# A change to a kernel

A Trainium2 kernel in Tile for eight cores. Each change is traced through the code before it is run; then its result is given, and at the end why.

## The inputs

From the reference program:

~~~python
D_MODEL = 2048
BATCH = 1
SEQ = 512
DEPTH = 1
HEAD_DIM = 128
ROPE_THETA = 10000.0
BLOCK = 128
A_PATTERNS = ((128, 1), (512, 4), (2048, 16))
A_HEADS_PER_GROUP = 4
A_GROUPS = len(A_PATTERNS)
A_HEADS = A_HEADS_PER_GROUP * A_GROUPS
A_QKV = A_HEADS * HEAD_DIM
A_OUT = A_HEADS_PER_GROUP * HEAD_DIM
B_Q_HEADS = 8
B_KV_HEADS = 2
B_GROUP = B_Q_HEADS // B_KV_HEADS
B_WINDOW = 128
B_Q = B_Q_HEADS * HEAD_DIM
B_KV = B_KV_HEADS * HEAD_DIM
IN_COLS = 3 * A_QKV + B_Q + 2 * B_KV + 2 * D_MODEL
PEER_HEADS = 8
PEER_QDIM = 256
PEER_HALF = PEER_QDIM // 2
N_KEYS = 128
N_EXPERTS = N_KEYS * N_KEYS
PEER_TOPK = 16
PEER_CHUNK = 128
PLE_DIM = 256
LN_EPS = 1e-5
DN_ALPHA = (2 * DEPTH) ** 0.25
DN_BETA = (8 * DEPTH) ** -0.25
kernel_name = "hybrid_dilated_swa_peer_deepnorm"
_drawn_inputs = setup_float32
def setup_float32(seed: int = 0) -> dict:
    key = jax.random.key(0)
    ks = jax.random.split(key, 18)
    f = jnp.float32
    def nrm(k, shape, scale):
        return jax.random.normal(k, shape, f) * scale
    return {
        "x": nrm(ks[0], (BATCH, SEQ, D_MODEL), 1.0),
        "p": nrm(ks[1], (DEPTH, BATCH, SEQ, PLE_DIM), 1.0),
        "w_in": nrm(ks[2], (DEPTH, D_MODEL, IN_COLS), D_MODEL ** -0.5),
        "sinks": nrm(ks[3], (DEPTH, B_Q_HEADS), 0.5),
        "w_branch_a": nrm(ks[4], (DEPTH, A_OUT, D_MODEL), A_OUT ** -0.5),
        "w_branch_b": nrm(ks[5], (DEPTH, B_Q, D_MODEL), B_Q ** -0.5),
        "w_out": nrm(ks[6], (DEPTH, D_MODEL, D_MODEL), DN_BETA * D_MODEL ** -0.5),
        "ln1_g": 1.0 + nrm(ks[7], (DEPTH, D_MODEL), 0.02),
        "ln1_b": nrm(ks[8], (DEPTH, D_MODEL), 0.02),
        "peer_wq": nrm(ks[9], (DEPTH, D_MODEL, PEER_HEADS * PEER_QDIM), D_MODEL ** -0.5),
        "peer_subkeys": nrm(ks[10], (DEPTH, PEER_HEADS, 2, N_KEYS, PEER_HALF), PEER_HALF ** -0.5),
        "peer_u": nrm(ks[11], (DEPTH, N_EXPERTS, D_MODEL), D_MODEL ** -0.5),
        "peer_v": nrm(ks[12], (DEPTH, N_EXPERTS, D_MODEL), DN_BETA * PEER_HEADS ** -0.5),
        "ple_gate": nrm(ks[13], (DEPTH, D_MODEL, D_MODEL), D_MODEL ** -0.5),
        "ple_proj": nrm(ks[14], (DEPTH, PLE_DIM, D_MODEL), DN_BETA * PLE_DIM ** -0.5),
        "ln2_g": 1.0 + nrm(ks[15], (DEPTH, D_MODEL), 0.02),
        "ln2_b": nrm(ks[16], (DEPTH, D_MODEL), 0.02),
    }
def setup_float32(seed=0):
    import zlib
    import numpy as np
    out = dict(_drawn_inputs(seed))
    spreads = {}
    factors = {'sinks': 8.0, 'ln2_g': 2.748, 'ln2_b': 2.901}
    for name, (base, spread) in spreads.items():
        noise = np.random.default_rng([zlib.crc32(name.encode()), seed]).standard_normal(out[name].shape)
        drawn = base * np.exp(spread * noise) if base else spread * noise
        out[name] = __import__('jax').numpy.asarray(drawn.astype(out[name].dtype))
    for name, factor in factors.items():
        out[name] = (out[name] * factor).astype(out[name].dtype)
    return out
def setup_inputs():
    return {k: jnp.asarray(v).astype(jnp.bfloat16) for k, v in setup_float32(0).items()}
~~~

## The kernel

This version passes the check below. Parts that the changes do not touch are left out, as marked.

~~~python
import numpy as np
import concourse.bass as bass
import concourse.tile as tile
from concourse import mybir
from concourse.kernels.custom_comms import mesh
BF = mybir.dt.bfloat16
F32 = mybir.dt.float32
U32 = mybir.dt.uint32
ALU = mybir.AluOpType
ACTF = mybir.ActivationFunctionType
AX = mybir.AxisListType
RG = [list(range(8))]
# ... lines 13 to 29 left out
def _tables():
    inv = 1.0 / (10000.0 ** (np.arange(0, 128, 2, dtype=np.float32) / np.float32(128)))
    tau = np.arange(512)
    nat = 2 * (tau % 256) + tau // 256
    ang = nat.astype(np.float32)[None, :] * inv.astype(np.float32)[:, None]
    c, s = np.cos(ang), np.sin(ang)
    rope = np.stack([np.concatenate([c, c], 0), np.concatenate([s, -s], 0)]).astype(np.float32)
    i = np.arange(128)
    blk = np.arange(128)
    off = 2 * (blk % 64) + blk // 64
# ... lines 40 to 46 stand in the diff
        g1o, g2o = dd % 2 == 0, dd % 8 == 0
        ok = [g0(0), g0(1), g1d, g2d, g0(-1), g0(0), g0(1), g1o, g1d, g2o, g2d]
        ma[p] = np.where(np.concatenate(ok, 1), 0.0, NEG)
    dq = off[:, None] - off[None, :]
    mb = np.where(np.concatenate([(dq + 128 >= 0) & (dq + 128 <= 127), (dq >= 0)], 1), 0.0, NEG)
# ... lines 52 to 58 stand in the diff
    import ml_dtypes
# ... lines 60 to 66 stand in the diff
    pid = nc.partition_id()
    par = pid % 2
    slot = pid // 2
    kvh = pid // 4
    x_d = ins["x"][0]
# ... lines 72 to 85 stand in the diff
                    nc.scalar.mul(out, in_, scale)
            else:
                if scale is None:
                    nc.vector.tensor_copy(out, in_)
# ... lines 90 to 96 stand in the diff
            return ps.tile([128, 8, 128], BF, name="auxt", tag="aux", bufs=2)
        def utr():
            return ps.tile([128, 8, 128], BF, name="utr", tag="utr", bufs=2)
        def b4(shape, dt, name):
            return blk.tile(shape, dt, name=name, tag="blk")
# ... lines 102 to 108 stand in the diff
            mesh.tile_mesh_allgather_device(tc, out, in_, "R p f -> S p R f", replica_groups=RG)
        with tc.manual_schedule(engines={mybir.EngineType.PE}):
            clock = [0.0]
            later = []
            def after(delay, cost, fn):
                later.append((clock[0] + delay, len(later), cost, fn))
            def due(limit):
                while True:
# ... lines 117 to 123 left out
            def pe(cost, fn, arrive=0.0):
                due(max(clock[0], arrive))
                clock[0] = max(clock[0], arrive)
                fn()
                clock[0] += cost
            fillers = []
            def fill():
                while any(e is not None for e in later):
                    nxt = min(e[0] for e in later if e is not None)
                    if nxt <= clock[0] or not fillers:
                        due(max(nxt, clock[0]))
                    else:
# ... lines 136 to 154 stand in the diff
                for h in range(2):
                    t = b4([128, 8, 256], BF, "wpair")
# ... lines 157 to 165 stand in the diff
            nc.scalar.dma_start(out=snk_b[:], in_=ins["sinks"][0:1, :].to_broadcast([128, 1]))
            ma = b4([128, 1408], BF, "ma")
            nc.scalar.dma_start(out=ma[:], in_=ma_d[bass.ds(par, 1), :, :].rearrange("a p t -> p (a t)"))
# ... lines 169 to 183 stand in the diff
                nc.sync.dma_start(out=lnr[n * 16:(n + 1) * 16, :], in_=ins[nm][0].rearrange("(c p) -> c p", p=128))
            wba = wk.tile([128, 4, 256], BF, name="wba", tag="ra")
            nc.sync.dma_start(out=wba[:], in_=ins["w_branch_a"][0].rearrange("(k p) c -> p k c", p=128))
            wbb = b4([128, 8, 256], BF, "wbb")
            nc.sync.dma_start(out=wbb[:], in_=ins["w_branch_b"][0].rearrange("(k p) c -> p k c", p=128))
            wo = []
            for k in range(2):
                t = b4([128, 2048], BF, "wo")
                nc.sync.dma_start(out=t[:], in_=ins["w_out"][0][k * 128:(k + 1) * 128, :])
                wo.append(t)
            xT = [t8([128, 8, 512], BF, "xT") for _ in range(2)]
            def x_block(tb):
                for h in range(2):
                    t = utr()
                    for k in range(8):
                        nc.tensor.transpose(t[:, k, :], xr[tb][:, (h * 8 + k) * 128:(h * 8 + k + 1) * 128], ident)
                    ov = xT[h][:].rearrange("p k (a m) -> p k a m", a=2)[:, :, :, tb * 64:(tb + 1) * 64]
                    evac(ov, t[:].rearrange("p k (m a) -> p k a m", a=2))
# ... lines 202 to 277 stand in the diff
                if kind == "b":
                    nc.scalar.activation(mx[:, 3:4], snk[:, 1:2], ACTF.Exp, bias=mx[:, 1:2])
                    nc.vector.tensor_tensor(mx[:, 2:3], mx[:, 2:3], mx[:, 3:4], ALU.add)
                nc.vector.reciprocal(mx[:, 2:3], mx[:, 2:3])
                def second():
                    t = auxt()
                    for m in range(n):
                        nc.tensor.transpose(t[:, m, :], pb[:, m * 128:(m + 1) * 128], ident)
                    pt = sm2([128, 7, 128], BF, "pt")
                    evac(pt[:, 0:n, :], t[:, 0:n, :])
                    def third():
# ... lines 289 to 295 stand in the diff
                            nc.tensor.transpose(t2[:, 0, :], ob[:], ident)
                            nc.scalar.copy(dst, t2[:, 0, :] if kind == "a" else t2[:, 0, :].rearrange("p (a m) -> p a m", a=2))
                            if done is not None:
                                done()
                        after(0.6 + n * 0.07, 0.07, fourth)
                    after(0.6 + n * 0.18, n * 0.07, third)
                after(1.2 + n * 0.35, n * 0.07, second)
            osA = cst.tile([128, 256], BF, name="osA")
            osB = cst.tile([128, 512], BF, name="osB")
            orA = b4([128, 8, 256], BF, "orA")
            orB = t8([128, 8, 512], BF, "orB")
            ob_v = osB[:].rearrange("p (a m) -> p a m", a=2)
# ... lines 308 to 336 stand in the diff
                st = [0]
                def part():
                    for k in range(st[0], st[0] + 4):
                        nc.tensor.matmul(q[:], gw[n](k, c), xall(k), start=k == 0, stop=k == 15)
                    st[0] += 4
                    if st[0] == 16:
                        nc.scalar.activation(sg[:, n * 2 + c, :], q[:], ACTF.Tanh, scale=0.5)
# ... lines 344 to 357 left out
            def tables():
# ... lines 359 to 362 left out
                for c in range(2):
                    nc.tensor.transpose(t[:, c, :], sk[:, c, :], ident)
                nc.scalar.copy(skT[:], t[:, 0:2, :])
            def p_table():
                t = utr()
                for tb in range(4):
                    for h in range(2):
                        nc.tensor.transpose(t[:, h * 4 + tb, :], pr[:, tb, h * 128:(h + 1) * 128], ident)
                for c in range(2):
# ... lines 372 to 396 stand in the diff
                    for c in range(16):
                        nc.tensor.matmul(st[:, 0:2 * n], ones, cat[:, c, :, :], start=c == 0, stop=c == 15)
                    mv = wk.tile([128, 3, n], F32, name="mv", tag="mv")
                    nc.vector.tensor_copy(mv[:, 0:2, :], st[:, 0:2 * n].rearrange("p (a t) -> p a t", a=2))
                    nc.vector.tensor_tensor(mv[:, 2, :], mv[:, 0, :], mv[:, 0, :], ALU.mult)
                    nc.vector.scalar_tensor_tensor(mv[:, 1, :], mv[:, 1, :], 1e-5, mv[:, 2, :], ALU.add, ALU.subtract)
                    nc.scalar.activation(mv[:, 1, :], mv[:, 1, :], ACTF.Sqrt)
                    nc.vector.reciprocal(mv[:, 1, :], mv[:, 1, :])
                    shp = [128, 16, n]
                    nc.vector.tensor_tensor(y, y, mv[:, 0:1, :].to_broadcast(shp), ALU.subtract)
                    nc.vector.tensor_tensor(y, y, mv[:, 1:2, :].to_broadcast(shp), ALU.mult)
# ... lines 408 to 414 stand in the diff
            sgv = sg[:].rearrange("p n (r t) -> p n r t", r=8)
            def branch(h, c, mg):
                hs = slice(h * 32, (h + 1) * 32)
                y = mm()
                for i in range(8):
                    nc.tensor.matmul(y[:, 256:512], wbb[:, i, c * 128:(c + 1) * 128],
                                     orB[:, i, :].rearrange("p (r t) -> p r t", r=8)[:, :, hs], start=i == 0, stop=i == 7)
                for j in range(4):
                    nc.tensor.matmul(y[:, 0:256], wba[:, j, c * 128:(c + 1) * 128], oA[:, j, :, hs], start=j == 0, stop=j == 3)
                m1 = wk.tile([128, 2, 256], BF, name="m1", tag="m1")
# ... lines 425 to 435 left out
            def mixed(h, mr):
                hs = slice(h * 32, (h + 1) * 32)
                q = aux()
                for r in range(8):
                    nc.tensor.matmul(q[:], ident, mr[:, r, :], start=r == 0, stop=r == 7)
                y = h1f[:, :, hs]
                nc.vector.scalar_tensor_tensor(y, xm[:, :, hs], ALPHA, q[:].rearrange("p (c t) -> p c t", c=16), ALU.mult, ALU.add)
                h1s = wk.tile([128, 16, 32], BF, name="h1s", tag="h1s", bufs=1)
                def cont():
# ... lines 445 to 451 stand in the diff
            tv = cst.tile([128, 4, 2, 16], F32, name="tv")
            ti = cst.tile([128, 4, 2, 16], U32, name="ti")
            bv = cst.tile([128, 4, 16], F32, name="bv")
            bi = cst.tile([128, 4, 16], U32, name="bi")
            gs = cst.tile([128, 4, 2], F32, name="gs")
            pk = cst.tile([128, 4, 3, 16], BF, name="pk")
            ksend = cst.tile([16, 3, 512], BF, name="ksend")
# ... lines 459 to 466 left out
            def queries(h):
                qT = sm2([128, 2, 256], BF, "qT")
                q = mm()
                for c in range(2):
                    for k in range(16):
                        nc.tensor.matmul(q[:, c * 256:(c + 1) * 256], wq(k, c), hk(h, k), start=k == 0, stop=k == 15)
                nc.scalar.copy(qT[:], q[:].rearrange("p (c t) -> p c t", c=2))
                after(4.2 + 1.0, 0.3, lambda: scores(h, qT))
            def scores(h, qT):
# ... lines 476 to 507 left out
                eq = wk.tile([128, 2, 32, 16], F32, name="eq", tag="w4", bufs=3)
                for c in range(2):
                    nc.vector.tensor_tensor(eq[:, c], abf[:, c, :].unsqueeze(2).to_broadcast([128, 32, 16]),
                                            iota16.unsqueeze(1).to_broadcast([128, 32, 16]), ALU.is_equal)
                    eqv = eq[:, c].rearrange("p (b k) a -> p b k a", b=2)
                    nc.vector.tensor_tensor(eqv, eqv, tif[:, :, c, :].unsqueeze(2).to_broadcast([128, 2, 16, 16]), ALU.mult)
# ... lines 514 to 520 stand in the diff
                    for c in range(3):
                        nc.tensor.transpose(t[0:16, c * 2 + tl, :], pk[:, h * 2 + tl, c, :], ident)
                nc.vector.tensor_copy(ksend[:, :, h * 256:(h + 1) * 256], t[0:16, 0:6, :].rearrange("p (c b) t -> p c (b t)", c=3))
                kr = wk.tile([128, 3, 32], BF, name="kr", tag="kr")
# ... lines 525 to 531 stand in the diff
                    nc.vector.tensor_tensor(oh[:, c], kr[:, c:c + 1, t0:t0 + 8].to_broadcast([128, 128, 8]), iota8, ALU.is_equal)
                nc.vector.tensor_tensor(oh[:, 0], oh[:, 0], kr[:, 2:3, t0:t0 + 8].to_broadcast([128, 128, 8]), ALU.mult)
                for e in range(2):
                    q = aux()
# ... lines 536 to 542 stand in the diff
                    gr[h] = g
                    for fn in on_gate[h]:
                        fn()
            def embed(c, pls):
                q = mm()
# ... lines 548 to 559 left out
            def embed_add(h, pls):
                plr = sm2([128, 8, 64], BF, "plr")
                a2a(plr[:], pls[h][:].rearrange("p s c t -> p s (c t)"))
                v = h1f[:, :, h * 32:(h + 1) * 32]
                nc.vector.scalar_tensor_tensor(v, v, 2.0 * ALPHA, plr[:].rearrange("p s (c t) -> p (s c) t", c=2), ALU.mult, ALU.add)
            on_gate = [[], []]
            def weigh(h, ec, gl):
# ... lines 567 to 579 stand in the diff
                        on_gate[h].append(lambda h=h: weigh(h, ec, gl))
                    else:
                        weigh(h, ec, gl)
            for h in range(2):
                mg = wk.tile([128, 2, 256], BF, name="mg", tag="mg")
                ms = t8([128, 8, 16, 32], BF, "ms")
                mr = t8([128, 8, 512], BF, "mr")
                if h == 0:
                    fill()
                for c in range(2):
                    pe(1.6, lambda c=c: branch(h, c, mg))
                pe(1.1, fillers.pop(0)[1])
# ... lines 592 to 598 stand in the diff
            while hT[1] is None:
                nxt = min(e[0] for e in later if e is not None)
                if fillers and nxt > clock[0]:
                    cost, fn = fillers.pop(0)
                    fn()
# ... lines 604 to 610 stand in the diff
            pls = [wk.tile([128, 8, 2, 32], BF, name="pls", tag="m1") for _ in range(2)]
            due(max(hready, clock[0]))
            for c in range(2):
# ... lines 614 to 626 stand in the diff
                q = mm()
                for ci in range(4):
                    c = c4 * 4 + ci
                    for ec in range(16):
                        nc.tensor.matmul(q[:, ci * 128:(ci + 1) * 128], vt[ec][:, c * 128:(c + 1) * 128],
                                         gr[b // 2][:, :, ec, bs], start=ec == 0, stop=ec == 15)
                evac(snd[:, :, c4 * 4:(c4 + 1) * 4, :], q[:].rearrange("p (c s i) -> p s c i", c=4, s=8))
            def finish_block(b, rcv):
                q = aux()
                for r in range(8):
                    nc.tensor.matmul(q[:, 0:256], ident, rcv[:, r, :], start=r == 0, stop=r == 7)
                y2 = wk.tile([128, 16, 16], F32, name="y2", tag="mg")
                nc.vector.scalar_tensor_tensor(y2[:], h1f[:, :, b * 16:(b + 1) * 16], 0.5, q[:, 0:256].rearrange("p (c i) -> p c i", c=16), ALU.mult, ALU.add)
                h2 = wk.tile([128, 16, 16], BF, name="h2", tag="h2")
# ... lines 641 to 647 stand in the diff
                fo = wk.tile([128, 2048], BF, name="fo", tag="w4", bufs=3)
                for h in range(2):
                    t = utr()
                    for c in range(8):
                        nc.tensor.transpose(t[:, c, :], frv[:, :, h * 8 + c], ident)
                    evac(fo[:, h * 1024:(h + 1) * 1024], t[:].rearrange("p c d -> p (c d)"))
                nc.sync.dma_start(out=o_v[b, 0], in_=fo[0:64, :])
                nc.scalar.dma_start(out=o_v[b, 1], in_=fo[64:128, :])
            for b in range(4):
                snd = wk.tile([128, 8, 16, 16], BF, name="snd", tag="w4", bufs=3)
                for c4 in range(4):
# ... lines 659 to 663 stand in the diff
~~~

## The check

Each version is built for the chip and then run in the instruction-level simulator with its race detector on. The run must end, and the outputs must be finite and agree with the reference within bounds. A version can fail by a data race, a semaphore race, a deadlock, NaN or inf, wrong values, a read of memory that it has not written, or a refusal by the build. The simulator fills memory that was never written with NaN and refuses most reads of bytes that still belong to an earlier tile. Tile gives a tile its slot at its first write; tiles of one tag take their slots in the order in which the code first writes them, while other ready work may be reordered; a deadlock over slots is found when the kernel is built.

## Change 1, to the kernel above

~~~diff
--- before.py
+++ after.py
@@ -40,7 +40,7 @@
     ma = np.zeros((2, 128, 1408), np.float32)
     for p in range(2):
         def g0(rel):
-            d = (2 * i + p)[:, None] - (128 * rel + off)[None, :]
+            d = (2 * i + p)[:, None] - (128 * rel + 2 * (blk % 64) + np.where(blk < 64, p, 1 - p))[None, :]
             return (d >= 0) & (d <= 128)
         dd = i[:, None] - i[None, :]
         g1d, g2d = (dd >= 0) & (dd % 2 == 0), (dd >= 0) & (dd % 8 == 0)
@@ -52,7 +52,7 @@
     ident = np.eye(128, dtype=np.float32)
     swap = np.roll(ident, 64, axis=0)
     ones = np.full((128, 128), 1.0 / 2048, np.float32)
-    iota = np.tile(np.repeat(np.arange(128, dtype=np.float32), 8)[None, :], (128, 1))
+    iota = np.tile(np.arange(128, dtype=np.float32)[None, :], (128, 1))
     return rope, ma, mb.astype(np.float32), np.concatenate([ident, swap, ones, iota], 1)
 def kernel(tc, ins, outs):
     from contextlib import ExitStack
@@ -60,7 +60,7 @@
     nc = tc.nc
     bf = ml_dtypes.bfloat16
     rope_np, ma_np, mb_np, c_np = _tables()
-    rope_d = nc.inline_tensor(rope_np, name="rope_tab")
+    rope_d = nc.inline_tensor(rope_np.astype(bf), name="rope_tab")
     ma_d = nc.inline_tensor(ma_np.astype(bf), name="mask_a")
     mb_d = nc.inline_tensor(mb_np.astype(bf), name="mask_b")
     c_d = nc.inline_tensor(c_np.astype(bf), name="consts")
@@ -72,14 +72,14 @@
     w_d = ins["w_in"][0]
     with ExitStack() as es:
         cst = es.enter_context(tc.tile_pool(name="cst", bufs=1))
-        blk = es.enter_context(tc.tile_pool(name="blk", bufs=19))
+        blk = es.enter_context(tc.tile_pool(name="blk", bufs=20))
         b8 = es.enter_context(tc.tile_pool(name="b8", bufs=6))
         wk = es.enter_context(tc.tile_pool(name="wk", bufs=2))
         ps = es.enter_context(tc.tile_pool(name="ps", bufs=2, space=bass.MemoryType.PSUM))
         flip = [0]
-        def evac(out, in_, scale=None):
+        def evac(out, in_, scale=None, act=False):
             flip[0] += 1
-            if flip[0] % 2:
+            if act or flip[0] % 2:
                 if scale is None:
                     nc.scalar.copy(out, in_)
                 else:
@@ -90,7 +90,7 @@
                 else:
                     nc.vector.tensor_scalar(out, in_, scale, None, ALU.mult)
         def mm():
-            return ps.tile([128, 512], F32, name="mm", tag="mm", bufs=2)
+            return ps.tile([128, 512], F32, name="mm", tag="mm", bufs=4)
         def aux():
             return ps.tile([128, 512], F32, name="aux", tag="aux", bufs=2)
         def auxt():
@@ -102,7 +102,7 @@
         def t8(shape, dt, name):
             return b8.tile(shape, dt, name=name, tag="b8")
         def sm2(shape, dt, name):
-            return wk.tile(shape, dt, name=name, tag="t2", bufs=5)
+            return wk.tile(shape, dt, name=name, tag="t2", bufs=6)
         def a2a(out, in_):
             mesh.tile_mesh_alltoall_device(tc, out, in_, replica_groups=RG)
         def ag(out, in_):
@@ -136,19 +136,26 @@
                         cost, fn = fillers.pop(0)
                         fn()
                         clock[0] += cost
-            cc = cst.tile([128, 1408], BF, name="cc")
+            cc = cst.tile([128, 512], BF, name="cc")
             nc.scalar.dma_start(out=cc[:], in_=c_d[:, :])
-            ident, swap, ones = (cc[:, i * 128:(i + 1) * 128] for i in range(3))
-            iota8 = cc[:, 384:1408].rearrange("p (i t) -> p i t", t=8)
+            ident, swap, ones, iota = (cc[:, i * 128:(i + 1) * 128] for i in range(4))
             xr = []
             for tb in range(4):
                 t = b4([128, 2048], BF, "xr")
                 nc.sync.dma_start(out=t[:], in_=x_d[tb * 128:(tb + 1) * 128, :])
                 xr.append(t)
+            wqd = []
+            v = w_d[:, bass.ds(pid * 512, 512)].rearrange("(k p) c -> p k c", p=128)
+            for h in range(4):
+                t = b4([128, 4, 512], BF, "wqd")
+                nc.sync.dma_start(out=t[:], in_=v[:, h * 4:(h + 1) * 4, :])
+                wqd.append(t)
             def load_mat(col):
                 t = b4([128, 16, 128], BF, "wm")
                 nc.sync.dma_start(out=t[:], in_=w_d[:, bass.ds(col, 128)].rearrange("(k p) c -> p k c", p=128))
                 return t
+            w_sn = load_mat(4096 + pid * 128 + kvh * 1024)
+            w_qB = load_mat(4608 + pid * 128)
             def load_pair(dram):
                 res = []
                 v = dram.rearrange("(k p) c -> p k c", p=128)
@@ -157,9 +164,10 @@
                     nc.sync.dma_start(out=t[:], in_=v[:, h * 8:(h + 1) * 8, :])
                     res.append(t)
                 return lambda k, c: res[k // 8][:, k % 8, c * 128:(c + 1) * 128]
-            rp = t8([128, 2, 768], F32, "rp")
+            rp = b4([128, 2, 1024], BF, "rp")
             nc.scalar.dma_start(out=rp[:, :, 0:512], in_=rope_d[:, :, :].rearrange("a p t -> p a t"))
             nc.scalar.dma_start(out=rp[:, :, 512:768], in_=rope_d[:, :, bass.ds(par * 256, 256)].rearrange("a p t -> p a t"))
+            nc.scalar.dma_start(out=rp[:, :, 768:1024], in_=rope_d[:, :, bass.ds(256 - par * 256, 256)].rearrange("a p t -> p a t"))
             mb = cst.tile([128, 256], BF, name="mb")
             nc.scalar.dma_start(out=mb[:], in_=mb_d[:, :])
             snk_b = cst.tile([128, 1], BF, name="snk_b")
@@ -169,15 +177,6 @@
             snk = cst.tile([128, 2], F32, name="snk")
             nc.vector.tensor_scalar(snk[:, 0:1], snk_b[:], 1.0 / SCALE, None, ALU.mult)
             nc.vector.tensor_copy(snk[:, 1:2], snk_b[:])
-            wm = {}
-            order = [("kB", 5632 + kvh * 128), ("vB", 5888 + kvh * 128), ("qB", 4608 + pid * 128)]
-            for g in range(3):
-                col = g * 512 + slot * 128
-                order += [(f"kA{g}", 1536 + col), (f"vA{g}", 3072 + col), (f"qA{g}", col)]
-            arrive = {}
-            for i, (nm, col) in enumerate(order):
-                wm[nm] = load_mat(col)
-                arrive[nm] = 12.0 + 3.25 * i
             gw = [load_pair(w_d[:, bass.ds(6144 + n * 2048 + pid * 256, 256)]) for n in range(2)]
             lnr = cst.tile([64, 128], BF, name="lnr")
             for n, nm in enumerate(("ln1_g", "ln1_b", "ln2_g", "ln2_b")):
@@ -202,76 +201,110 @@
             for tb in range(4):
                 pe(1.1, lambda tb=tb: x_block(tb), 4.5 + 1.7 * tb)
             xm = cst.tile([128, 16, 64], BF, name="xm")
-            xo = t8([128, 16, 256], BF, "xo")
-            for h in range(2):
-                nc.vector.tensor_copy(xo[:, h * 8:(h + 1) * 8, :], xT[h][:, :, bass.ds(par * 256, 256)])
             for h in range(2):
                 nc.vector.tensor_copy(xm[:, h * 8:(h + 1) * 8, :], xT[h][:, :, bass.ds(pid * 64, 64)])
+            iot = cst.tile([128, 128, 8], BF, name="iot")
+            nc.vector.tensor_copy(iot[:], iota.unsqueeze(2).to_broadcast([128, 128, 8]))
+            iota8 = iot[:]
             def xall(k):
                 return xT[k // 8][:, k % 8, :]
-            def to_blocks(dst, src):
-                nc.scalar.copy(dst.rearrange("p (b a m) -> p a b m", b=4, a=2), src.rearrange("p (a b m) -> p a b m", b=4, a=2))
-            def project(w, own):
-                n = 256 if own else 512
+            zs = t8([128, 8, 512], BF, "zs")
+            zr = t8([128, 8, 512], BF, "zr")
+            zsn = cst.tile([128, 512], BF, name="zsn")
+            zrn = t8([128, 8, 512], BF, "zrn")
+            def quad(j):
                 q = mm()
                 for k in range(16):
-                    nc.tensor.matmul(q[:, 0:n], w[:, k, :], xo[:, k, :] if own else xall(k), start=k == 0, stop=k == 15)
-                return q
-            def roped(nm, own):
-                n = 256 if own else 512
-                tab = rp[:, :, 512:768] if own else rp[:, :, 0:512]
-                o = cst.tile([128, n], BF, name=nm)
-                def first():
-                    q = project(wm[nm], own)
-                    a = wk.tile([128, 2, 512], BF, name="ra", tag="ra")
-                    nc.vector.tensor_tensor(a[:, 0, 0:n], q[:, 0:n], tab[:, 0, :], ALU.mult)
-                    nc.vector.tensor_tensor(a[:, 1, 0:n], q[:, 0:n], tab[:, 1, :], ALU.mult)
-                    def second():
+                    nc.tensor.matmul(q[:], wqd[k // 4][:, k % 4, j * 128:(j + 1) * 128], xall(k), start=k == 0, stop=k == 15)
+                nc.scalar.copy(zs[:, 2 * j, :], q[:])
+                nc.vector.tensor_copy(zs[:, 2 * j + 1, 0:256], q[:, 256:512])
+                nc.vector.tensor_copy(zs[:, 2 * j + 1, 256:512], q[:, 0:256])
+            def single(w, dst):
+                q = mm()
+                for k in range(16):
+                    nc.tensor.matmul(q[:], w[:, k, :], xall(k), start=k == 0, stop=k == 15)
+                nc.scalar.copy(dst, q[:])
+            zq = cst.tile([128, 512], BF, name="zq")
+            for j in range(4):
+                pe(4.2, lambda j=j: quad(j), 11.0 + 2.0 * j)
+            a2a(zr[:], zs[:])
+            pe(4.2, lambda: single(w_sn, zsn[:]), 19.0)
+            ag(zrn[:], zsn[:])
+            pe(4.2, lambda: single(w_qB, zq[:]), 22.0)
+            def blocks(ap):
+                return ap.rearrange("p (b a m) -> p a b m", b=4, a=2)
+            def halves(ap):
+                return ap.rearrange("p (a b m) -> p a b m", a=2, b=4)
+            def roped(src, tab, dst, in_blocks):
+                n, w = src.shape[1], src.shape[2]
+                a = wk.tile([128, 2, 768], BF, name="ra", tag="ra")
+                for e in range(2):
+                    nc.vector.tensor_tensor(a[:, e, 0:n * w].rearrange("p (n w) -> p n w", n=n), src,
+                                            tab[:, e:e + 1, :].to_broadcast([128, n, w]), ALU.mult)
+                def second():
+                    for c0 in range(0, n * w, 512):
+                        m = min(512, n * w - c0)
                         r = aux()
-                        nc.tensor.matmul(r[:, 0:n], ident, a[:, 0, 0:n], start=True, stop=False)
-                        nc.tensor.matmul(r[:, 0:n], swap, a[:, 1, 0:n], start=False, stop=True)
-                        if own:
-                            nc.scalar.copy(o[:], r[:, 0:n])
+                        nc.tensor.matmul(r[:, 0:m], ident, a[:, 0, c0:c0 + m], start=True, stop=False)
+                        nc.tensor.matmul(r[:, 0:m], swap, a[:, 1, c0:c0 + m], start=False, stop=True)
+                        if in_blocks:
+                            nc.scalar.copy(blocks(dst), halves(r[:]))
                         else:
-                            to_blocks(o[:], r[:])
-                    after(n * 0.0082 + 1.6, n * 0.001, second)
-                pe(n * 0.0082, first, arrive[nm])
-                return o
-            def values(nm, own):
-                nb = 2 if own else 4
-                o = cst.tile([128, nb, 128], BF, name=nm)
-                if own:
-                    def first():
-                        q = mm()
-                        for b in range(nb):
-                            for k in range(16):
-                                nc.tensor.matmul(q[:, b * 128:(b + 1) * 128], xo[:, k, b * 128:(b + 1) * 128], wm[nm][:, k, :], start=k == 0, stop=k == 15)
-                        nc.scalar.copy(o[:], q[:, 0:nb * 128].rearrange("p (b c) -> p b c", b=nb))
-                    pe(2.1, first, arrive[nm])
-                    return o
-                def first():
-                    q = project(wm[nm], False)
-                    v_ = sm2([128, 512], BF, "v_")
-                    to_blocks(v_[:], q[:])
-                    def second():
-                        t = auxt()
-                        for b in range(4):
-                            nc.tensor.transpose(t[:, b, :], v_[:, b * 128:(b + 1) * 128], ident)
-                        nc.scalar.copy(o[:], t[:, 0:4, :])
-                    after(4.2 + 1.0, 0.3, second)
-                pe(4.2, first, arrive[nm])
-                return o
+                            nc.scalar.copy(dst[:, c0:c0 + m], r[:, 0:m])
+                after(1.3, n * w * 0.001, second)
+            def tokens_major(src, n, o):
+                t = auxt()
+                for b in range(n):
+                    nc.tensor.transpose(t[:, b, :], src[:, b * 128:(b + 1) * 128], ident)
+                nc.scalar.copy(o[:], t[:, 0:n, :])
+            tab_t, tab_o, tab_ox = rp[:, :, 0:512], rp[:, :, 512:768], rp[:, :, 512:1024]
+            qB = cst.tile([128, 512], BF, name="qB")
+            kB = cst.tile([128, 512], BF, name="kB")
+            vB = cst.tile([128, 4, 128], BF, name="vB")
+            qAt = cst.tile([128, 768], BF, name="qAt")
+            kA0 = cst.tile([128, 512], BF, name="kA0")
+            kA12 = cst.tile([128, 512], BF, name="kA12")
+            vA0 = cst.tile([128, 4, 128], BF, name="vA0")
+            vA1 = cst.tile([128, 2, 128], BF, name="vA1")
+            vA2 = cst.tile([128, 2, 128], BF, name="vA2")
+            zf = zrn[:].rearrange("p r t -> p (r t)")
+            def consume_a():
+                roped(zr[:, 3:4, :], tab_ox, kA0[:], True)
+                roped(zr[:, 0:3, 0:256], tab_o, qAt[:], False)
+                roped(zr[:, 4:6, 0:256], tab_o, kA12[:], False)
+                v_ = sm2([128, 512], BF, "v_")
+                nc.vector.tensor_copy(blocks(v_[:]), halves(zr[:, 6, :]))
+                after(1.5, 0.3, lambda: tokens_major(v_[:], 4, vA0))
+                after(0.5, 0.15, lambda: tokens_major(zr[:, 7, 0:256], 2, vA1))
+            def consume_b():
+                roped(zq[:].unsqueeze(1), tab_t, qB[:], True)
+                kz = sm2([128, 512], BF, "kz")
+                nc.vector.tensor_copy(kz[:], zf[:, bass.ds(2048 + kvh * 512, 512)])
+                roped(kz[:].unsqueeze(1), tab_t, kB[:], True)
+                v_ = sm2([128, 512], BF, "v_")
+                vz = sm2([128, 512], BF, "vz")
+                nc.vector.tensor_copy(vz[:], zf[:, bass.ds(3072 + kvh * 512, 512)])
+                nc.vector.tensor_copy(blocks(v_[:]), halves(vz[:]))
+                after(2.5, 0.3, lambda: tokens_major(v_[:], 4, vB))
+                v2 = sm2([128, 256], BF, "v2")
+                nc.vector.tensor_copy(v2[:], zf[:, bass.ds(pid * 256, 256)])
+                after(2.5, 0.15, lambda: tokens_major(v2[:], 2, vA2))
             def nat(t, b):
                 return t[:, b * 128:(b + 1) * 128]
             def attend(kind, pieces, mask, init, dst, done=None):
                 n = len(pieces)
                 w = n * 128
-                s = ps.tile([128, 1024], F32, name="s", tag="s", bufs=1)
-                for m, (ql, kr, _) in enumerate(pieces):
-                    nc.tensor.matmul(s[:, m * 128:(m + 1) * 128], ql, kr, start=True, stop=True)
                 sm = wk.tile([128, 896], F32, name="sm", tag="w4", bufs=3)
-                mx = wk.tile([128, 4], F32, name="mx", tag="mx")
-                nc.vector.tensor_tensor_reduce(sm[:, 0:w], s[:, 0:w], mask, 1.0, init, ALU.add, ALU.max, mx[:, 0:1])
+                mx = wk.tile([128, 5], F32, name="mx", tag="mx", bufs=6)
+                for c0 in range(0, n, 4):
+                    s = mm()
+                    m1 = min(n, c0 + 4)
+                    for m in range(c0, m1):
+                        nc.tensor.matmul(s[:, (m - c0) * 128:(m - c0 + 1) * 128], pieces[m][0], pieces[m][1], start=True, stop=True)
+                    last = m1 == n
+                    sl = slice(c0 * 128, m1 * 128)
+                    nc.vector.tensor_tensor_reduce(sm[:, sl], s[:, 0:(m1 - c0) * 128], mask[:, sl], 1.0, init if c0 == 0 else mx[:, 4:5],
+                                                   ALU.add, ALU.max, mx[:, 0:1] if last else mx[:, 4:5])
                 nc.vector.tensor_scalar(mx[:, 1:2], mx[:, 0:1], -SCALE, None, ALU.mult)
                 pb = sm2([128, 896], BF, "pb")
                 nc.scalar.activation(pb[:, 0:w], sm[:, 0:w], ACTF.Exp, bias=mx[:, 1:2], scale=SCALE, accum_out=mx[:, 2:3])
@@ -289,7 +322,7 @@
                         o = aux()
                         for m in range(n):
                             nc.tensor.matmul(o[:, 0:128], pt[:, m, :], pieces[m][2], start=m == 0, stop=m == n - 1)
-                        ob = wk.tile([128, 128], BF, name="ob", tag="ob")
+                        ob = wk.tile([128, 128], BF, name="ob", tag="ob", bufs=3)
                         nc.vector.tensor_scalar(ob[:], o[:, 0:128], mx[:, 2:3], None, ALU.mult)
                         def fourth():
                             t2 = auxt()
@@ -308,29 +341,24 @@
             def attend_b(b):
                 pcs = [(nat(qB, b), nat(kB, kb), vB[:, kb, :]) for kb in ((b - 1, b) if b else (0,))]
                 attend("b", pcs, mb[:, (0 if b else 128):256], snk[:, 0:1], ob_v[:, :, b * 64:(b + 1) * 64],
-                       (lambda: ag(orB[:], osB[:])) if b == 3 else None)
+                       (lambda: (ag(orB[:], osB[:]), after(4.0, 0.0, lambda: None))) if b == 3 else None)
             def attend_a(u):
                 sl = slice(u * 128, (u + 1) * 128)
-                pcs = [(qA[0][:, sl], nat(kA[0], kb), vA[0][:, kb, :]) for kb in ((1, 2, 3) if u else (0, 1))]
+                pcs = [(qAt[:, sl], nat(kA0, kb), vA0[:, kb, :]) for kb in ((1, 2, 3) if u else (0, 1))]
                 for g in (1, 2):
                     for kb in range(u + 1):
-                        pcs.append((qA[g][:, sl], kA[g][:, kb * 128:(kb + 1) * 128], vA[g][:, kb, :]))
+                        qo, ko = g * 256, (g - 1) * 256
+                        pcs.append((qAt[:, qo + u * 128:qo + (u + 1) * 128], kA12[:, ko + kb * 128:ko + (kb + 1) * 128], (vA1 if g == 1 else vA2)[:, kb, :]))
                 attend("a", pcs, ma[:, 512:1408] if u else ma[:, 0:512], -3e38, osA[:, sl],
-                       (lambda: (ag(orA[:], osA[:]), after(6.5, 0.0, lambda: None))) if u else None)
-            kB = roped("kB", False)
-            vB = values("vB", False)
-            qB = roped("qB", False)
-            kA, vA, qA = [], [], []
-            for g in range(3):
-                own = g > 0
-                kA.append(roped(f"kA{g}", own))
-                vA.append(values(f"vA{g}", own))
-                if g == 0:
-                    for b in range(4):
-                        after(0.1 + 3.0 * b, 0.2, lambda b=b: attend_b(b))
-                qA.append(roped(f"qA{g}", True))
-            after(3.2, 0.5, lambda: attend_a(0))
-            after(5.6, 0.5, lambda: attend_a(1))
+                       (lambda: ag(orA[:], osA[:])) if u else None)
+            consume_a()
+            after(2.0, 0.0, consume_b)
+            after(6.5, 0.4, lambda: attend_a(0))
+            after(8.6, 0.4, lambda: attend_b(0))
+            after(9.8, 0.6, lambda: attend_a(1))
+            after(12.0, 0.2, lambda: attend_b(1))
+            after(14.0, 0.2, lambda: attend_b(2))
+            after(16.0, 0.2, lambda: attend_b(3))
             sg = b4([128, 4, 512], BF, "sg")
             def gate(n, c):
                 q = mm()
@@ -372,25 +400,33 @@
                     for a in range(2):
                         nc.vector.tensor_copy(pT[:, c, :].rearrange("p (h a r t) -> p a r h t", h=2, a=2, r=4)[:, a],
                                               t[:, c * 4:(c + 1) * 4, :].rearrange("p r (h t a) -> p a r h t", h=2, a=2)[:, a])
-            uts = []
-            def u_load():
+            uts, urs = [], []
+            def u_fetch():
+                if len(urs) < 16:
+                    ec = len(urs)
+                    ur = b4([128, 2048], BF, "ur")
+                    nc.sync.dma_start(out=ur[:], in_=ins["peer_u"][0][ec * 128:(ec + 1) * 128, :])
+                    urs.append(ur)
+            def u_load(act=False):
                 ec = len(uts)
-                ur = wk.tile([128, 2048], BF, name="ur", tag="ur", bufs=2)
-                nc.sync.dma_start(out=ur[:], in_=ins["peer_u"][0][ec * 128:(ec + 1) * 128, :])
+                if ec < 12 or ec >= len(urs):
+                    u_fetch()
                 ut = b4([128, 16, 128], BF, "ut")
                 uts.append(ut)
                 for h in range(2):
                     t = utr()
                     for k in range(8):
-                        nc.tensor.transpose(t[:, k, :], ur[:, (h * 8 + k) * 128:(h * 8 + k + 1) * 128], ident)
-                    evac(ut[:, h * 8:(h + 1) * 8, :], t[:])
+                        nc.tensor.transpose(t[:, k, :], urs[ec][:, (h * 8 + k) * 128:(h * 8 + k + 1) * 128], ident)
+                    evac(ut[:, h * 8:(h + 1) * 8, :], t[:], act=act)
+            for _ in range(2):
+                u_fetch()
             fillers.append((0.3, tables))
             fillers.append((0.6, p_table))
             for _ in range(12):
                 fillers.append((1.1, u_load))
             def layer_norm(y, n, gi, dst, cont):
                 cat = wk.tile([128, 16, 2, n], BF, name="cat", tag="cat", bufs=1)
-                nc.scalar.copy(cat[:, :, 0, :], y)
+                nc.vector.tensor_copy(cat[:, :, 0, :], y)
                 nc.scalar.activation(cat[:, :, 1, :], y, ACTF.Square)
                 def stats():
                     st = aux()
@@ -408,7 +444,7 @@
                     nc.vector.tensor_tensor(y, y, lnp[:, gi, :].unsqueeze(2).to_broadcast(shp), ALU.mult)
                     nc.vector.tensor_tensor(dst, y, lnp[:, gi + 1, :].unsqueeze(2).to_broadcast(shp), ALU.add)
                     cont()
-                after(0.4 + 0.06 * n, 0.55, stats)
+                after(0.5 + 0.04 * n, 0.55, stats)
             h1f = cst.tile([128, 16, 64], F32, name="h1f")
             hT = [None, None]
             oA = orA[:].rearrange("p (j a) (r t) -> p j (a r) t", j=4, r=4)
@@ -445,7 +481,7 @@
                     hT[h] = t8([128, 8, 512], BF, "hT")
                     ag(hT[h][:], h1s[:].rearrange("p c t -> p (c t)"))
                     nc.vector.tensor_tensor(y, y, lnp[:, 1, :].unsqueeze(2).to_broadcast([128, 16, 32]), ALU.add)
-                    after(11.5, 4.2, lambda: queries(h))
+                    after(9.0, 4.2, lambda: queries(h))
                 layer_norm(y, 32, 0, h1s[:], cont)
             def hk(h, k):
                 return hT[h][:, :, k * 32:(k + 1) * 32]
@@ -514,7 +550,7 @@
                     idf = wk.tile([128, 32], F32, name="idf", tag="idf")
                     nc.vector.tensor_reduce(idf[:], eq[:, c], AX.X, ALU.add)
                     nc.vector.tensor_copy(pk[:, hb, c, :], idf[:].rearrange("p (b k) -> p b k", b=2))
-                after(17.0 if h == 0 else 22.0, 0.4, lambda: pack(h))
+                after(16.0 if h == 0 else 20.0, 0.4, lambda: pack(h))
             def pack(h):
                 t = auxt()
                 for tl in range(2):
@@ -525,7 +561,7 @@
                 mesh.tile_mesh_alltoall_device(tc, kr[:], ksend[:, :, h * 256:(h + 1) * 256], "R k c (S t) -> S (R k) c t", replica_groups=RG)
                 gsd = t8([128, 8, 16, 32], BF, "gsd")
                 for t0 in range(0, 32, 8):
-                    after(6.5 + t0 * 0.28, 0.6, lambda t0=t0: one_hot(h, t0, kr, gsd))
+                    after((16.0 if h == 0 else 14.0) + t0 * 0.3, 0.6, lambda t0=t0: one_hot(h, t0, kr, gsd))
             def one_hot(h, t0, kr, gsd):
                 oh = wk.tile([128, 2, 128, 8], BF, name="oh", tag="w4", bufs=3)
                 for c in range(2):
@@ -536,7 +572,7 @@
                     for i in range(4):
                         nc.tensor.matmul(q[:, i * 128:(i + 1) * 128], oh[:, 1, :, e * 4 + i], oh[:, 0, :, e * 4 + i], start=True, stop=True)
                     a = t0 + e * 4
-                    evac(gsd[:].rearrange("p s l t -> p (s l) t")[:, :, a:a + 4], q[:].rearrange("p (t i) -> p i t", t=4))
+                    evac(act=True, out=gsd[:].rearrange("p s l t -> p (s l) t")[:, :, a:a + 4], in_=q[:].rearrange("p (t i) -> p i t", t=4))
                 if t0 == 24:
                     g = t8([128, 8, 16, 32], BF, "gr")
                     a2a(g[:].rearrange("p s l t -> p s (l t)"), gsd[:].rearrange("p s l t -> p s (l t)"))
@@ -567,13 +603,11 @@
                 gv = gr[h][:, :, ec, :]
                 nc.vector.tensor_tensor(gv, gv, gl[:, h * 256:(h + 1) * 256].rearrange("p (r t) -> p r t", r=8), ALU.mult)
             def expert(ec):
-                while len(uts) <= ec:
-                    u_load()
                 q = mm()
                 for h in range(2):
                     for k in range(16):
                         nc.tensor.matmul(q[:, h * 256:(h + 1) * 256], uts[ec][:, k, :], hk(h, k), start=k == 0, stop=k == 15)
-                gl = wk.tile([128, 512], BF, name="gl", tag="gl", bufs=10)
+                gl = wk.tile([128, 512], BF, name="gl", tag="gl", bufs=8)
                 nc.scalar.activation(gl[:], q[:], ACTF.Gelu)
                 for h in range(2):
                     if gr[h] is None:
@@ -592,7 +626,7 @@
                 for c2 in range(8):
                     pe(0.55, lambda c2=c2: w_out_part(c2, mg, ms))
                 a2a(mr[:], ms[:].rearrange("p s c t -> p s (c t)"))
-                after(9.0, 2.1, lambda h=h, mr=mr: mixed(h, mr))
+                after(5.2, 2.1, lambda h=h, mr=mr: mixed(h, mr))
             pj = cst.tile([128, 2, 256], BF, name="pj")
             nc.sync.dma_start(out=pj[:], in_=ins["ple_proj"][0].rearrange("(k p) c -> p k c", p=128))
             pg = load_pair(ins["ple_gate"][0])
@@ -604,7 +638,7 @@
                     clock[0] += cost
                 else:
                     due(max(nxt, clock[0]))
-            hready = clock[0] + 9.5
+            hready = clock[0] + 8.0
             while fillers:
                 cost, fn = fillers.pop(0)
                 pe(cost, fn)
@@ -614,13 +648,23 @@
                 pe(4.8, lambda c=c: embed(c, pls), hready)
             for h in range(2):
                 embed_add(h, pls)
+            vt = []
+            def v_fetch():
+                ec = len(vt)
+                if ec < 16:
+                    t = b4([128, 2048], BF, "vt")
+                    nc.sync.dma_start(out=t[:], in_=ins["peer_v"][0][ec * 128:(ec + 1) * 128, :])
+                    vt.append(t)
             for ec in range(16):
-                pe(4.2 if ec < len(uts) else 5.3, lambda ec=ec: expert(ec))
-            vt = []
-            for ec in range(16):
-                t = b4([128, 2048], BF, "vt")
-                nc.sync.dma_start(out=t[:], in_=ins["peer_v"][0][ec * 128:(ec + 1) * 128, :])
-                vt.append(t)
+                if len(uts) < 16:
+                    u_fetch()
+                    if ec >= 1:
+                        pe(1.1, lambda: u_load(True))
+                else:
+                    v_fetch()
+                pe(4.2, lambda ec=ec: expert(ec))
+            while len(vt) < 16:
+                v_fetch()
             o_v = outs[0][0].rearrange("(r4 b i a) d -> b a r4 i d", r4=4, b=4, i=16, a=2)
             def v_part(b, c4, snd):
                 bs = slice((b % 2) * 16, (b % 2) * 16 + 16)
@@ -641,7 +685,7 @@
                 def cont():
                     fr = wk.tile([128, 8, 256], BF, name="fr", tag="w4", bufs=3)
                     ag(fr[:], h2[:].rearrange("p i c -> p (i c)"))
-                    after(8.0, 1.1, lambda: write_block(b, fr))
+                    after(6.2, 1.1, lambda: write_block(b, fr))
                 layer_norm(y2[:], 16, 2, h2[:].rearrange("p i c -> p c i"), cont)
             def write_block(b, fr):
                 frv = fr[:].rearrange("p r (i c) -> p (r i) c", c=16)
@@ -659,5 +703,5 @@
                     pe(4.25, lambda c4=c4: v_part(b, c4, snd))
                 rcv = wk.tile([128, 8, 256], BF, name="rcv", tag="w4", bufs=3)
                 a2a(rcv[:], snd[:].rearrange("p s c i -> p s (c i)"))
-                after(4.5, 0.6, lambda b=b, rcv=rcv: finish_block(b, rcv))
+                after(3.6, 0.6, lambda b=b, rcv=rcv: finish_block(b, rcv))
             fill()
~~~

### Trace

1. The diff in order.
- `g0` mask uses `p` / `1 - p` for the two block halves; `iota` is 128 wide; rope table is BF; `cc` is 512 columns, and `iot` [128,128,8] is new.
- `blk` 19→20, `mm` 2→4, `t2` 5→6; tag `s` is gone. `evac` gains `act`.
- `wqd` (4), `w_sn`, `w_qB` replace the twelve `wm`; `rp` moves from `b8` to `blk`.
- `xo`, `project`, `values` are removed; `quad`, `single`, an all-to-all into `zr`, a gather into `zrn`, and `consume_a`/`consume_b` are added.
- `attend` works in chunks of four pieces through `mm`; `mx` has 5 columns and 6 bufs, `ob` 3.
- `qAt`, `kA12`, `vA1`, `vA2` replace the per-group lists; event times change.
- `ur` moves to `blk` with `u_fetch`; `v_fetch` interleaves; `gl` 10→8; LN delays change.

2. PSUM. `mm` takes 4 banks, `aux` (shared by `auxt`) 2, `utr` 2: 8 of 8. The old sum was 2 + 2 (`s`, 4 KiB) + 2 + 2. It fits.

3. SBUF growth. `blk` +4096, `t2` +1792, `iot` +2048, `cc` −1792, `ra` 2×1024 = +2048, `gl` −2048, `ob` +256, `zsn` and `zq` +2048, old `ur` −8192. The q/k/v constants are 8704 bytes both before (5×1024 + 7×512) and after. Net is about +256 plus small `mx` padding. The whole total cannot be formed, and the growth is small.

4. Do the columns land on the right cores? Core j computes columns 512j to 512j+511: j = 0..2 is qA of groups 0..2, 3..5 kA, 6 and 7 vA0 and vA1. `quad(j)` makes head slot j and writes `zs[:, 2*j]` as is and `zs[:, 2*j + 1]` with halves swapped. Destination d has slot d//2 and par d%2, so each receiver gets its own half first. `zr[:, 0:3, 0:256]` is the own-parity q, `zr[:, 4:6, 0:256]` kA1 and kA2, `zr[:, 7, 0:256]` vA1. Correct.

5. `w_sn` column: pid 0..3 gives 4096 + 128·pid, which is vA2. Pid 4 gives 4096 + 512 + 1024 = 5632 = kB0; pid 6 gives 5888 = vB0. In `zf`, `pid*256` = slot·512 + par·256 selects the own half of vA2; 2048 + 512·kvh is row 4 + kvh (kB); 3072 + 512·kvh is row 6 + kvh (vB). Every row is written by the gather before these reads.

6. Rope and mask with own-first order. `tab_ox` is `rp[:, :, 512:1024]`: own half, then `256 - par*256`, the other. After `blocks`, column c of block kb holds token 128·kb + 2(c%64) + (p if c<64 else 1−p), exactly the new `g0`. vA0 gets the same permutation. Pieces for u = 1 are kb 1,2,3 then g1 0,1, g2 0,1, matching mask order `g0(-1), g0(0), g0(1), g1o, g1d, g2o, g2d`. The bf16 tables add one rounding before a product that was already rounded to bf16; finite and small.

7. `attend` with n = 7: first chunk columns 0:512, init −3e38, result `mx[:, 4:5]`; second chunk 512:896, init `mx[:, 4:5]`, result `mx[:, 0:1]`. n = 4 or less goes directly to column 0. Each piece is one matmul with start and stop. The Trainium skill says `first_mm` clears bits over the bank, not data, so sibling pieces stand. `mx[:, 4:5]` is read only after being written. The pointer init form is already used with `snk`.

8. Is `iota8` still [128,128,8] with value i? `iota.unsqueeze(2).to_broadcast` copied into `iot` gives that, and 127 is exact in bf16.

9. Tag `ra`: `wba` holds one of two slots until `branch`, so the five rope tiles share one. `consume_a` writes `a` for kA0, qAt, kA12; the PE events at +1.3 come in that same order. Each `second` frees the slot for the next DVE write, and qB, kB follow. No PE instruction needs a later one's release.

10. Tag `t2`: v_, kz, vz, v_, v2, then pb/pt. The first v_ is transposed at +1.5, before `consume_b` at +2.0; kz and vz are freed by DVE reads. Six slots suffice.

11. Can a gate's open `mm` tile block an attend? With parts of about 1.05, gate 2 stays open across A0, B0, both A1 chunks and B1: six `mm` tiles. Three of those are freed by `tensor_tensor_reduce` alone. Tile takes slots from a free pool, so the fixed one does not stall the others.

12. `blk` order: 19 tiles load (xr 4, wqd 4, 2 singles, rp, ma, gw 4, wbb, wo 2), then sg and orA, and later ur0, ur1. At `u_load` 11 live tiles are 12 ut, ur11..13, and at most pg 2 and the `peer_wq` pair if it comes through `load_pair`: 19 of 20. By the expert loop `embed` is done; ec=0 fetches ur14 (15 live), ec=1 fetches ur15 and loads ut12, ec=4 loads ut15. From ec=5, vt takes what `expert` released: about 12 live. `uts[ec]` exists at each trip.

13. `b8`: xT 2, zs, zr, zrn, orB = 6. zs frees on its send; zr and zrn after the consumes; xT after the gates. Later hT 2, gsd and gr per half come to 6. No overflow.

14. Is `gl` = 8 a deadlock? The ninth GELU waits for `weigh(1, 0)`, which needs `gr[1]`. PE can still run experts 8..11 into four `mm` banks, so 12 experts may precede the last one-hot, as before with 10 + 2. Taking hT[1] as time 0, experts start near 22 and expert 8 near 64; queries run near 13, scores near 26, pack near 50, the last one-hot near 74 if the omitted lines add no delay. About two experts of slack remain. ACT is not manually scheduled, so the one-hot `evac(act=True)` need not sit behind a waiting GELU.

15. Do the gates finish before `branch` reads `sg`? Replaying events from `consume_a`: attend_b(3) starts near +17.5, its last transpose near +23.3, and its `after(4.0, ...)` ends near +27.4. PE event costs are about 9; with sixteen parts of about 1.05 all four gates end near +25.5. Part costs and any guard are in left-out lines, so this stays a risk. `tables` and `p_table`, the first two fillers, run in `fill()`, ahead of the scheduled `layer_norm` and `embed`.

16. Removed names: `wm`, `arrive`, `xo`, `to_blocks` and the `qA` list have no remaining reader in the printed lines. `evac` by keyword matches its signature. The two SBUF inputs of the new DVE operations start at partition 0, so the quadrant hazard is absent.

17. Weighing. No certain fault appears. The riskiest new access is the gathered data indexed by `pid*256` and `kvh*512`, closed by step 5; the residual risks are the gate timing in step 15 and `gl` in step 14. The forecast is a pass.

Verdict before the run: it passes the check (chance of passing: 77 in 100).

### Result

The version passed the check.

## Why change 1 passed

A near version deadlocked:

~~~text
concourse.bass_interp.DeadlockException: Deadlock detected!
Tile mx_529 (needed by I-535, InstCustomDveAnt from kernel.py::306) is waiting for a slot of tag 'mx' (without tag= or offset=, a tile's tag is its name) of pool 'wk' (bufs=2); all of that tag's slots are held by mx_492, mx_518.
If the tiles on a line above must be live at the same time, raise bufs= for their tag or give some of them another tag.
Core 0, ins I-540, InstCustomDveAnt from kernel.py::306 deadlocked waiting for instruction I-535, InstCustomDveAnt from kernel.py::306 to complete in instruction I-540
[cut]
~~~

From that version to this one:

~~~diff
--- before.py
+++ after.py
@@ -103,5 +103,5 @@
             return b8.tile(shape, dt, name=name, tag="b8")
         def sm2(shape, dt, name):
-            return wk.tile(shape, dt, name=name, tag="t2", bufs=5)
+            return wk.tile(shape, dt, name=name, tag="t2", bufs=6)
         def a2a(out, in_):
             mesh.tile_mesh_alltoall_device(tc, out, in_, replica_groups=RG)
@@ -296,5 +296,5 @@
                 w = n * 128
                 sm = wk.tile([128, 896], F32, name="sm", tag="w4", bufs=3)
-                mx = wk.tile([128, 5], F32, name="mx", tag="mx")
+                mx = wk.tile([128, 5], F32, name="mx", tag="mx", bufs=6)
                 for c0 in range(0, n, 4):
                     s = mm()
@@ -323,5 +323,5 @@
                         for m in range(n):
                             nc.tensor.matmul(o[:, 0:128], pt[:, m, :], pieces[m][2], start=m == 0, stop=m == n - 1)
-                        ob = wk.tile([128, 128], BF, name="ob", tag="ob")
+                        ob = wk.tile([128, 128], BF, name="ob", tag="ob", bufs=3)
                         nc.vector.tensor_scalar(ob[:], o[:, 0:128], mx[:, 2:3], None, ALU.mult)
                         def fourth():
@@ -608,5 +608,5 @@
                     for k in range(16):
                         nc.tensor.matmul(q[:, h * 256:(h + 1) * 256], uts[ec][:, k, :], hk(h, k), start=k == 0, stop=k == 15)
-                gl = wk.tile([128, 512], BF, name="gl", tag="gl", bufs=10)
+                gl = wk.tile([128, 512], BF, name="gl", tag="gl", bufs=8)
                 nc.scalar.activation(gl[:], q[:], ACTF.Gelu)
                 for h in range(2):
~~~

The place that could most easily have broken is the lifetime of `mx` across overlapping `attend` calls. Each call writes `mx` when its scores are reduced, and still reads `mx[:, 2:3]` in `third`, at `ob`, two deferred PE events later. Between those points, other events put further calls on PE: `attend_a(0)` at 6.5, `attend_b(0)` at 8.6, `attend_a(1)` at 9.8.

PE order is fixed by `tc.manual_schedule`. If a third call's score matmuls precede the first call's `third`, a third `mx` is needed while two are live.

The near version had `tag="mx"` with the pool's two slots. Its message says `mx_529` waits for a slot held by `mx_492` and `mx_518`, and I-540 waits for I-535. Likely the cycle closes through tag `t2`: the `pb` of the waiting call needs this reduce, the code first writes it before the holders' `pt`, and the holders' own `third` matmuls need that `pt`. The message is cut before that link.

Six `attend` calls exist in all, four of `attend_b` and two of `attend_a`. With `bufs=6` no `mx` of these calls waits for another's slot. The rule comes from the message: tiles live at once need that many slots.

`t2` and `ob` were widened and `gl` cut from 10 slots to 8 in the same edit; whether five slots of `t2` or two of `ob` would also have stuck is not run.

On a chip. No chip run of this version is shown, and a pass in the simulator leaves that open.

The trace in hindsight. The forecast was right, but not by the deciding step. No step counted live `mx` tiles: step 1 lists "6 bufs", step 7 checks only the columns. Step 3 weighs only its bytes, as "small `mx` padding".

Step 10's "Six slots suffice" is asserted without counting overlapping `pb` and `pt`; the pass settles it. Step 11 frees score banks by `tensor_tensor_reduce` "alone", yet that reduce needs an `mx` slot, which is just what stuck in the near version. Its "Three of those" is also miscounted: of the six `mm` tiles one is the gate's and five are score tiles. Step 13 leaves out `ms` and `mr`, which also take `b8` slots.

Steps 14 and 15 rest on left-out lines and guessed times; the pass settles both for this build. Step 12's "if it comes through `load_pair`" is also a guess.

To carry over. When a change moves deferred calls closer together under a fixed PE order, count, for each tag, the tiles written by one event and last read in a later one, against that tag's `bufs`.
